# Three-block network with several attention forms, gating and feed-forward layers

A Trainium2 kernel in Tile, and a series of changes to it. Each change is traced through the code, then its result is given.

The network keeps eight [P, S] tiles `X` of 512 tokens in SBUF and updates them through three blocks. In `mla`, the part the changes touch, four rounds of two heads each compute scores on TensorE into PSUM tiles of role "sc", an exponential with row maximum and row sum on ScalarE and VectorE, and then transposes and value matmuls that `later` holds back by two steps. The next pair's `kv`, `q`, `scales` and `keys`, together with output gates, wait in `self.fillers`, and each of a round's eight `self.fill()` calls pops one if any is left. Tiles come from tagged pools: "t", "g", "q" and "s" in SBUF, `raw`, `wh` and `wl` for weights, and PSUM roles such as "ms". Data dependences and slot grants in first-write order per tag order the engines.

## The inputs

The reference program's inputs, by name, type and shape:

~~~text
x: float32 [1, 512, 1024]
p: float32 [1, 1, 512, 256]
rel_bias: float32 [32, 4]
norm_mix_g: float32 [1, 1024]
w_in: float32 [1, 1024, 5640]
b_if: float32 [1, 8]
m_conv_w: float32 [1, 4, 1024]
m_conv_b: float32 [1, 1024]
m_norm_g: float32 [1, 512]
da_lambda: float32 [1, 4, 64]
da_norm_g: float32 [1, 512]
w_br_m: float32 [1, 512, 1024]
w_br_d: float32 [1, 512, 1024]
w_out: float32 [1, 1024, 1024]
norm_ffn_g: float32 [1, 1024]
w_up: float32 [1, 1024, 5632]
ffn_conv_w: float32 [1, 3, 5632]
ffn_conv_b: float32 [1, 5632]
w_down: float32 [1, 2816, 1024]
norm_ple_g: float32 [1, 1024]
w_ple_gate: float32 [1, 1024, 1024]
w_ple: float32 [1, 256, 1024]
norm_final_g: float32 [1024]
l0_norm_2: float32 [1024]
l0_w_in_2: float32 [1024, 4096]
l0_w_out_2: float32 [1024, 1024]
l1_norm_2: float32 [1024]
l1_w_in_2: float32 [1024, 1472]
l1_q_a_norm_2: float32 [256]
l1_w_uq_2: float32 [256, 1536]
l1_kv_a_norm_2: float32 [128]
l1_w_ukv_2: float32 [128, 2048]
l1_q_head_norm_2: float32 [192]
l1_k_head_norm_2: float32 [192]
l1_w_out_2: float32 [1024, 1024]
l2_norm_2: float32 [1024]
l2_w_in_2: float32 [1024, 2560]
l2_q_head_norm_2: float32 [64]
l2_k_head_norm_2: float32 [64]
l2_sinks_2: float32 [16]
l2_w_out_2: float32 [1024, 1024]
l3_norm_2: float32 [1024]
l3_w_in_2: float32 [1024, 4096]
l3_w_out_2: float32 [1024, 1024]
c_3: float32 [1, 1024]
w_ada_3: float32 [1, 1024, 9216]
b_ada_3: float32 [1, 9216]
norm_pre_g_3: float32 [1, 3, 1024]
norm_post_g_3: float32 [1, 3, 1024]
ffn_w_gate_3: float32 [1, 2, 1024, 2816]
ffn_w_up_3: float32 [1, 2, 1024, 2816]
ffn_w_down_3: float32 [1, 2, 2816, 1024]
w_in_3: float32 [1, 1024, 2568]
sgu_ln_g_3: float32 [1, 512]
sgu_ln_b_3: float32 [1, 512]
sgu_w_3: float32 [1, 8, 128, 128]
sgu_b_3: float32 [1, 8, 128]
fox_b_f_3: float32 [1, 8]
gnorm_a_g_3: float32 [1, 512]
gnorm_b_g_3: float32 [1, 512]
w_out_3: float32 [1, 1024, 1024]
~~~

## The kernel

This version passes the check below. Parts that the changes do not touch are left out, as marked.

~~~python
import math
from contextlib import ExitStack
import numpy as np
import concourse.bass as bass
import concourse.tile as tile
from concourse import mybir
from concourse._compat import with_exitstack
F32 = mybir.dt.float32
F32R = mybir.dt.float32r
BF = mybir.dt.bfloat16
AF = mybir.ActivationFunctionType
ALU = mybir.AluOpType
AX = mybir.AxisListType
P = 128
S = 512
D = 1024
NB = S // P
ALL = slice(0, S)
HALVES = (slice(0, S // 2), slice(S // 2, S))
ROWS = (slice(0, 64), slice(64, P))
EPS = 1e-6
NEG = -1e30
FF = 2816
NF = FF // P
def _units(w, g):
    k, n = w.shape
    kc = k // P
    return w.reshape(kc, P, n // g, g).transpose(2, 1, 0, 3).reshape(n // g, P, kc * g)
def _cols(v):
    return v.reshape(-1, P).T
def _pad_cols(w, places, width=P):
    out = np.zeros((w.shape[0], width), w.dtype)
    at = 0
    for start, n in places:
        out[:, start:start + n] = w[:, at:at + n]
        at += n
    return out
def _pairs(a, b):
    k = a.shape[0]
    n = a.shape[1] // P
    return np.stack([a.reshape(k, n, P), b.reshape(k, n, P)], axis=2).reshape(k, 2 * n * P)
def _tok(w):
    a, b = _units(w[:512], 256), _units(w[512:], 256)
    return np.stack([a, b], axis=1).reshape(-1, P, 1024)
def _down(w):
    big, small = [], []
    for h in range(2):
        r = w[h * 1408:(h + 1) * 1408]
        big.append(_tok(r[:1024]))
        small.append(_units(r[1024:], 256))
    return np.concatenate(big), np.concatenate(small)
# ... lines 52 to 86 left out
_CONST = ["ident", "anti", "mask_t", "mask_q", "mask_sb", "ntri", "swap"]
_VEC = [
# ... lines 89 to 94 left out
_VOFF = {}
# ... lines 96 to 99 left out
NV = _o
def layout(i):
    f = np.float32
    A = {k: np.asarray(v) for k, v in i.items()}
# ... lines 104 to 196 left out
    return {k: np.ascontiguousarray(v) for k, v in r.items()}
def idle():
    pass
class Norm:
    def __init__(self, net, gain, n=D, square_scale=None, split=True):
        self.net, self.gain, self.n, self.sq_scale = net, gain, n, square_scale
        self.x, self.acc, self.cols, self.split = [], None, None, split
# ... lines 204 to 225 left out
    def rstd(self, sl=ALL):
        net = self.net
        n = (sl.stop - sl.start) // P
        ps = net.colsum(self.acc, sl) if self.cols is None else self.cols[:, :n]
        self.cols = None
        return net.rpow(net.ms_eps(ps, self.n, n), n)
    def stats(self):
        rc = self.rstd()
        return self.net.bcast([rc[:, j:j + 1] for j in range(NB)]), rc
    def rows(self, sl, role):
        rc = self.rstd(sl)
        return self.net.bcast_ps([rc[:, j:j + 1] for j in range((sl.stop - sl.start) // P)], role)
class Net:
    def __init__(self, ctx, tc, d):
        self.tc, self.nc, self.d = tc, tc.nc, d
        nc = self.nc
        pool = lambda name, bufs, **k: ctx.enter_context(tc.tile_pool(name=name, bufs=bufs, **k))
# ... lines 243 to 291 left out
    def const(self, shape, dt, tag):
        return self.cp.tile(shape, dt, tag=tag, name=tag)
    def v(self, name, k=0):
        o, _ = _VOFF[name]
        return self.vec[:, o + k:o + k + 1]
    def t(self, dt=F32, name="t"):
        return self.tp.tile([P, S], dt, tag="t", name=name)
    def g(self, dt=F32, name="g"):
        return self.gp.tile([P, S], dt, tag="g", name=name)
    def q(self, dt=F32, name="q"):
        return self.qp.tile([P, S], dt, tag="q", name=name)
    def s(self, n=16, name="s"):
        return self.sp.tile([P, 32], F32, tag="s", name=name)[:, :n]
    def psm(self, name="pm"):
        self.turns = (self.turns + 1) % 5
        if self.wide and self.turns < 2:
            return self.psa(name, "sc")
        return self.pm.tile([P, S], F32, tag="pm", name=name)
    def psa(self, name, role="ms"):
        return self.pa[role].tile([P, S], F32, tag=role, name=name)
    def fill(self, n=1):
        for _ in range(n):
            if self.fillers:
                self.fillers.pop(0)()
    def fill_all(self):
        self.fill(len(self.fillers))
    def background(self, n=1):
        for _ in range(n):
            if self.bg:
                self.bg.pop(0)()
    def split(self, src):
        nc = self.nc
        h, l = self.t(F32R, "hi"), self.t(F32R, "lo")
        nc.scalar.copy(h, src)
        nc.vector.tensor_tensor(l, src, h.bitcast(F32), ALU.subtract)
        return h, l
    def split_scaled(self, src, g):
        nc = self.nc
        h, l = self.t(F32R, "hi"), self.t(F32R, "lo")
        nc.scalar.activation(h, src, AF.Identity, bias=0.0, scale=g)
        nc.vector.scalar_tensor_tensor(l, src, g, h.bitcast(F32), ALU.mult, ALU.subtract)
        return h, l
    def load(self, name, u, kc, g):
        nc = self.nc
        n = kc * g
        raw = self.rawp.tile([P, 1024], F32, tag="raw", name="raw")
        nc.sync.dma_start(raw[:, :n], self.d[name][u])
        wh = self.whp.tile([P, 1024], F32R, tag="wh", name="wh")
        wl = self.wlp.tile([P, 1024], F32R, tag="wl", name="wl")
# ... lines 341 to 369 left out
    def prefetch(self, pieces):
        self.loaded.update(((name, i), self.load(name, i, 8, P)) for name, i in pieces)
# ... lines 372 to 378 left out
    def prepare(self, first, w, table=None):
        if table:
            with self.tc.issue_after(self.last.ins):
                self.nc.scalar.preload_act_table_set(table)
        w.extend(self.load(name, i, 8, P) for name, i in first)
# ... lines 384 to 393 left out
    def out_units(self, units, x, evac, held=0, turn=None, ahead=None, skip=0):
        def part(w, j, c, o, sl, n):
            wj, kc = w
            xs = [(h[:, sl], l[:, sl]) for h, l in x[4 * j:4 * j + kc]]
            self.mm(o, wj, c * P, xs, start=j == 0, stop=j == n - 1)
        def load(piece):
            name, i, kc = piece
            return self.load(name, i, kc, 256), kc
        n = len(units) - held
        two = range(skip, skip + 2) if n - skip >= 2 else range(0)
        if two:
            J = len(units[skip])
# ... lines 406 to 440 left out
    def down_units(self, name, half):
        return [[(name, 2 * (4 * half + u), 4), (name, 2 * (4 * half + u) + 1, 4), (name + "s", 4 * half + u, 3)] for u in range(4)]
# ... lines 443 to 457 left out
    def sums(self, out, sq, c, n, first, last=True):
        sel = self.ones[:, 0:1] if n == 1 else self.selq
        for j in range(NB):
            self.nc.tensor.matmul(out[:, 4 * j + c:4 * j + c + n], sq[:, j * P:(j + 1) * P], sel, start=first and j == 0, stop=last, skip_group_check=True)
    def rpow(self, ms, n, name="rc"):
        r = self.s(n, name)
        self.nc.gpsimd.tensor_tensor(r, ms, self.nhalf[:, :n], ALU.pow)
        return r
    def ms_eps(self, ps, n, width):
        m = self.s(width, "ms")
        self.nc.vector.tensor_scalar(m, ps, 1.0 / n, EPS, ALU.mult, ALU.add)
        return m
    def bcast_ps(self, cols, role="ms"):
        ps = self.psa("bc", role)
        for j, col in enumerate(cols):
            self.nc.tensor.matmul(ps[:, j * P:(j + 1) * P], col.to_broadcast([P, P]), self.ident, start=True, stop=True)
        return ps
    def bcast(self, cols, name="rB"):
        ps = self.bcast_ps(cols)
        b = self.t(F32, name)
        self.nc.vector.tensor_copy(b, ps)
        return b
    def tile_stats(self, tiles, n):
        m = Norm(self, None, n, split=False)
        for k, x in enumerate(tiles):
            m.add(k, x)
        return m
    def sig_gate(self, ps, rb, out):
        self.nc.vector.tensor_tensor(out, ps, rb, ALU.mult)
        self.nc.scalar.activation(out, out, AF.Tanh, bias=0.0, scale=0.5)
    def scaled(self, name, n, f, tag):
        o = _VOFF[name][0]
        r = self.const([P, n], F32, tag)
        self.nc.vector.tensor_scalar(r, self.vec[:, o:o + n], f, None, ALU.mult)
        return r
    def load_x(self, k, ordered=False):
        t = self.t(F32, "X")
        ins = self.nc.sync.dma_start(t, self.d["x"][k * P:(k + 1) * P])
        if ordered:
            self.last = self.tc.keep_in_program_order(ins)
        return t
    def block1(self, third):
# ... lines 500 to 522 left out
        ig, fg, zero, lf = self.t(F32, "ig"), self.t(F32, "fg"), self.t(F32, "zero"), []
        def gates():
            nc.scalar.activation(ig[0:4], iff[0:4], AF.Identity, bias=self.v("bif")[0:4], scale=1.0)
            nc.scalar.activation(fg[0:4], iff[32:36], AF.Identity, bias=self.v("bif")[32:36], scale=1.0)
            lf.append(self.log1p_exp(fg, 4))
        def stabilizer():
            lf.append(self.log_sigmoid(fg, lf.pop(), 4))
            nc.vector.memset(zero[0:4], 0.0)
            nc.vector.tensor_tensor_scan(m[0:4], lf[0][0:4], ig[0:4], 0.0, add, ALU.max)
            nc.scalar.activation(em[0:4], m[0:4], AF.Exp, bias=0.0, scale=-1.0)
        def decays(sb):
            o = sb * P
            G = self.t(F32, "G")
# ... lines 536 to 543 left out
        def columns():
            ps = self.psa("cps")
            with self.tc.issue_after(self.pe.ins):
                for sb, c in enumerate(cc):
                    nc.tensor.transpose(ps[:, 4 * sb:4 * sb + 4], c[0:4, 0:P], self.ident[0:4, 0:4])
            nc.vector.tensor_copy(ccol, ps[:, 0:16])
# ... lines 550 to 613 left out
        def branch_gate(i):
            ps = self.proj("w1_g", i, xg)
            th = self.g(F32, "ga")
            self.sig_gate(ps, rb, th)
            tha.append(th)
        def branch_m(u):
            for i, ps in self.proj_pairs("w_br_m", hm, [u]):
                nc.vector.scalar_tensor_tensor(tha[i], tha[i], 1.0, ps, add, mult)
# ... lines 622 to 626 left out
        def branch_gate_d(i):
            ps = self.proj("w1_g", 8 + i, xg)
            th = self.t(F32, "gb")
            self.sig_gate(ps, rb, th)
            thb.append(th)
# ... lines 632 to 653 left out
    def log_sigmoid(self, x, a, n):
        r = self.t(F32, "lsr")
        self.nc.vector.scalar_tensor_tensor(r[0:n], x[0:n], 0.0, a[0:n], ALU.min, ALU.subtract)
        return r
# ... lines 658 to 672 left out
    def mlstm(self, q, k, v, R, ccol):
# ... lines 674 to 677 left out
        for h in range(4):
            num = self.psa("num", "po")
            for sb in range(NB):
# ... lines 681 to 686 left out
                nc.scalar.activation(dt[:, o:], pd[:, o:], AF.Exp, bias=ccol[:, 4 * sb + h:4 * sb + h + 1], scale=1.0)
                ps = self.psa("sT", "sc")
                nc.tensor.matmul(ps[:, o:], k[h][:, o:o + P], q[h][:, o:], start=True, stop=True)
                nc.vector.scalar_tensor_tensor(dt[:, o:], ps[:, o:], scale, dt[:, o:], ALU.mult, ALU.mult)
# ... lines 691 to 694 left out
            n = self.t(F32, "num")
            nc.scalar.copy(n, num)
            nums.append(n)
        return den, nums
    def da_tables(self):
# ... lines 700 to 702 left out
        scr = self.dp.tile([4, 640], F32, tag="t5s", name="t5s")
        for a in range(2):
            sl = slice(a * 320, (a + 1) * 320)
            oh = self.t(F32, "oh")
            nc.sync.dma_start(oh[0:64, 0:320], d["t5"][:, sl])
            ps = self.psa("t5")
            nc.tensor.matmul(ps[0:4, 0:320], rel[0:64, 0:4], oh[0:64, 0:320], start=True, stop=True)
            rows = self.t(F32, "t5r")
            nc.vector.tensor_copy(rows[0:4, 0:320], ps[0:4, 0:320])
            nc.sync.dma_start(scr[:, sl], rows[0:4, 0:320])
        lm = self.t(F32, "lm")
        nc.sync.dma_start(lm[:, 0:256], d["dlam"].to_broadcast([P, 256]))
        e = self.s(4, "lam")
        for a in range(2):
            nc.vector.tensor_tensor_reduce(lm[:, 256 + 64 * a:320 + 64 * a], lm[:, 128 * a:128 * a + 64], lm[:, 128 * a + 64:128 * a + 128], 1.0, 0.0, ALU.mult, ALU.add, e[:, a:a + 1])
        nc.scalar.activation(e[:, 0:2], e[:, 0:2], AF.Exp)
        nlam = self.const([P, 1], F32, "nlam")
        nc.vector.scalar_tensor_tensor(nlam, e[:, 1:2], -(0.8 - 0.6), e[:, 0:1], ALU.add, ALU.subtract)
        return scr, nlam
    def da_bias(self, scr, h):
# ... lines 723 to 725 left out
        nc.sync.dma_start(rev, bass.AP(row.tensor, row.offset, [[1, P], [1, S]]))
        ps = self.psa("unrev")
        nc.tensor.matmul(ps, self.c["anti"], rev, start=True, stop=True)
        b = self.t(F32, "bt")
        nc.scalar.copy(b, ps)
        return b
    def diff_attention(self, dq, dk, dv, scr, nlam):
# ... lines 733 to 737 left out
        def apply(p, qb, h):
            if qb == NB - 1:
                po.append(self.psa("dao", "po"))
            aT = self.transposed(p, qb)
            for kb in range(qb + 1):
                nc.tensor.matmul(po[h][:, qb * P:P * (qb + 1)], dv[kb][:, h * P:(h + 1) * P], aT[:, kb * P:(kb + 1) * P], start=kb == 0, stop=kb == qb)
            if qb > 0:
                return
            y = self.t(F32, "dao")
            nc.scalar.copy(y, po[h])
            sq = self.q(F32, "sq")
            nc.scalar.activation(sq, po[h], AF.Square)
            self.side.append(lambda: stats(y, sq, h))
        def stats(y, sq, h):
            ms = self.s(4, "ms")
            nc.vector.scalar_tensor_tensor(ms, self.colsum(sq), 1.0 / P, esum[:, 4 * h:4 * h + 4], mult, add)
            r = self.rpow(ms, 4)
            self.side.append(lambda: normed(y, r, h))
        def normed(y, r, h):
            bps = self.bcast_ps([r[:, j:j + 1] for j in range(NB)])
            nc.vector.scalar_tensor_tensor(y, y, gd[:, h:h + 1], bps, mult, mult)
            hd.append(self.split(y))
        for h in range(4):
            bt = self.da_bias(scr, h)
            for qb in range(NB - 1, -1, -1):
                n = P * (qb + 1)
                prob = []
                f = self.s(8, "dac")
                sc = [self.psa("das", "sc") for _ in ROWS]
                for ps, r in zip(sc, ROWS):
                    nc.tensor.matmul(ps[:, :n], dq[h][r, qb * P:n], dk[h][r, :n], start=True, stop=True)
                for a, ps in enumerate(sc):
# ... lines 770 to 784 left out
    def transposed(self, p, qb):
        nc = self.nc
        n = P * (qb + 1)
        ps = self.psa("tr", "tr")
        for kb in range(qb + 1):
            nc.tensor.transpose(ps[:, kb * P:(kb + 1) * P], p[:, kb * P:(kb + 1) * P], self.ident)
        aT = self.t(F32, "aT")
        nc.scalar.copy(aT[:, :n], ps[:, :n])
        return aT
    def ffn1(self, norm):
# ... lines 795 to 799 left out
        for half in range(2):
            prod = []
            for i in range(11 * half, 11 * half + 11):
# ... lines 803 to 814 left out
                nc.vector.tensor_tensor(ys[0], ys[0], ys[1], mult)
                prod.append(self.split(ys[0]))
            if half == 1:
                self.pt = []
                for k in range(2):
                    p = self.t(F32, "p")
                    nc.sync.dma_start(p, self.d["p"][k * P:(k + 1) * P])
                    self.pt.append(self.split(p))
            def evac(i, ps, sl, half=half):
                nc.vector.tensor_tensor(self.X[i], ps, self.X[i], add)
                if half == 1:
                    nxt.add(i, self.X[i])
            self.out_units(self.down_units("w_dn1", half), prod, evac)
        return nxt
    def ple(self, norm):
# ... lines 830 to 833 left out
        for u in range(2):
            w = self.load("w_ple", u, 2, 512)
            for c in range(4):
                ps = self.psm()
                self.mm(ps, w, c * P, self.pt)
                e = self.g(F32, "pe")
                nc.scalar.copy(e, ps)
                pe.append(e)
        rb, _ = norm.stats()
# ... lines 843 to 845 left out
        nxt = Norm(self, lambda k: gg[:, k:k + 1])
        nx2 = Norm(self, None, square_scale=lambda k: self.v("norm_final", k), split=False)
        for i in range(8):
            ps = self.proj("w_pleg", i, xg)
# ... lines 850 to 856 left out
    def final_norm(self, na, nb):
# ... lines 858 to 860 left out
        pb = self.colsum(nb.acc)
        mb = self.s(NB, "mb")
        nc.vector.scalar_tensor_tensor(mb, pb, 1.0 / D, r1, mult, mult)
        nc.vector.tensor_tensor(mb, mb, r1, mult)
        nc.vector.tensor_scalar(mb, mb, EPS, None, add)
        rc = self.rpow(mb, NB)
        nc.vector.tensor_tensor(rc, rc, r1, mult)
        rb = self.bcast([rc[:, j:j + 1] for j in range(NB)])
        r1b = self.bcast([r1[:, j:j + 1] for j in range(NB)])
        for k in range(8):
            nc.vector.scalar_tensor_tensor(self.X[k], self.X[k], self.v("norm_final", k), r1b, mult, mult)
        return rb, rc
    def gated(self, o, g):
# ... lines 874 to 877 left out
        nc.vector.tensor_tensor(o, o, th, ALU.mult)
        return self.split(o)
    def out_half(self, name, y, norm=None):
        for i in range(8):
            ps = self.proj(name, i, y)
            self.nc.vector.scalar_tensor_tensor(self.X[i], ps, 0.5, self.X[i], ALU.mult, ALU.add)
            if norm is not None:
                norm.add(i, self.X[i])
# ... lines 886 to 898 left out
    def stick_breaking(self, xg, rb, rc, norm):
# ... lines 900 to 905 left out
        def group(grp):
# ... lines 907 to 916 left out
            def values():
                vt.extend(self.t(F32, "svt") for _ in range(2))
                def evac(ps, tp):
                    for b in range(2):
                        tb = 2 * tp + b
                        nc.scalar.activation(vt[tp][:, b * 256:(b + 1) * 256], ps[:, b * 256:(b + 1) * 256], AF.Identity, bias=0.0, scale=rc[:, tb:tb + 1])
                self.tok_major("w_l0v", grp, xg, evac)
            work = [lambda c=c, a=a: qk(c, a) for c in range(2) for a in range(2)] + [values]
            return work, (q, k, vt)
        def gate(i):
            ps = self.proj("w_l0g", i, xg)
            y = self.g(F32, "gr")
            nc.vector.tensor_tensor(y, ps, rb, mult)
            g.append(y)
        work, cur = group(0)
        for f in work:
            f()
        for grp in range(4):
            if grp < 3:
                self.fillers, nxt = group(grp + 1)
            else:
                self.fillers = [lambda i=i: gate(i) for i in range(8)]
            for c in range(2):
                o[2 * grp + c] = self.t(F32, "sbo")
            for c in range(2):
                last = self.sb_pair(*cur, c, o[2 * grp + c], pre)
            self.fill_all()
            cur = nxt
        with self.tc.issue_after(last.ins):
            y = [self.gated(o[i], g[i]) for i in range(8)]
        self.out_half("w_l0o", y, norm)
    def sb_pair(self, q, k, vt, c, out, pre):
        nc = self.nc
        place = {(1, 0): (0, 0), (3, 0): (0, 384), (1, 1): (1, 0), (3, 1): (1, 384), (2, 0): (2, 0), (2, 1): (2, 256), (0, 0): (3, 0), (0, 1): (4, 0)}
        bank = {(1, 0): (0, 0), (3, 0): (0, 384), (1, 1): (1, 0), (3, 1): (1, 384), (2, 0): (2, 0), (2, 1): (3, 0), (0, 0): (4, 0), (0, 1): (5, 0)}
        parts = [[(0, slice(0, S))], [(1, slice(0, S))], [(2, slice(0, 256)), (3, slice(256, S))], [(4, slice(0, S))], [(5, slice(0, S))]]
        roles = ["sc", "sc", "tr", "ms", "sc", "sc"]
        sp, hi, lo, pr = ([None] * 5 for _ in range(4))
        z = [None] * 6
        reg = lambda tiles, sb, par: tiles[place[sb, par][0]][:, place[sb, par][1]:place[sb, par][1] + S - sb * P]
        zreg = lambda sb, par: z[bank[sb, par][0]][:, bank[sb, par][1]:bank[sb, par][1] + S - sb * P]
        width = lambda sl: slice(0, sl.stop - sl.start)
        po, last = None, None
        for tiles, blocks in (((0, 1, 2), (1, 2, 3)), ((3, 4), (0,))):
            for t in tiles:
                for b, _ in parts[t]:
                    z[b] = self.psa("z", roles[b])
            for sb in blocks:
                for par, r in enumerate(ROWS):
                    nc.tensor.matmul(zreg(sb, par), k[c][r, sb * P:(sb + 1) * P], q[c][r, sb * P:], start=sb < 3, stop=False, skip_group_check=True)
            for t in tiles:
                for sb, par in [m for m in place if place[m][0] == t]:
                    nc.tensor.matmul(zreg(sb, par)[:, 0:P], self.bf["ident"], self.bf["mask_sb"], start=False, stop=False, skip_group_check=True)
                e = self.t(F32, "sbe")
                with self.tc.issue_after(pre.ins):
# ... lines 972 to 977 left out
                sp[t] = e
                hi[t], lo[t] = self.split(e)
            self.fill(2)
            for t in tiles:
# ... lines 982 to 996 left out
            if po is None:
                po = self.psa("sbo", "po")
            for sb in blocks:
                for par in range(2):
                    col = (sb % 2) * 256 + (2 * c + par) * 64
                    nc.tensor.matmul(po[ROWS[par], sb * P:], vt[sb // 2][:, col:col + 64], reg(pr, sb, par), start=sb == 1, stop=sb == 0, skip_group_check=True)
        nc.vector.tensor_copy(out, po)
        return last
    def mla(self, norm, third):
        nc, d = self.nc, self.d
        mult, add = ALU.mult, ALU.add
        xg = norm.x
        cos, sin = self.t(F32, "cos"), self.t(F32, "sin")
        nc.sync.dma_start(cos, d["cs_tab"][:, 0:S])
        nc.sync.dma_start(sin, d["cs_tab"][:, S:2 * S])
        rb, rc = norm.stats()
        lat = {}
        def latent(i):
            ps = self.proj("w_l1", i, xg)
            lat[i] = self.t(F32, "lat")
            nc.vector.tensor_tensor(lat[i], ps, rb, mult)
# ... lines 1018 to 1020 left out
        latent(1)
        rkb = self.bcast([rk[:, j:j + 1] for j in range(NB)])
        nc.vector.scalar_tensor_tensor(kvl, kvl, self.v("kv_a"), rkb, mult, mult)
        kvs = [self.split(kvl)]
        latent(3)
        ql, kpe = [lat[0], lat[1]], lat[3]
        vq = self.ms_eps(self.colsum(self.tile_stats(ql, 256).acc), 256, NB)
        qs = [self.split_scaled(ql[k], self.v("q_a", k)) for k in range(2)]
        sq = self.q(F32, "sq")
        nc.scalar.activation(sq, kpe, AF.Square)
        nc.vector.memset(sq[64:128], 0.0)
        kcol = self.colsum(sq)
        mulc, addc = self.const([P, 16], F32, "mulc"), self.const([P, 16], F32, "addc")
        for j in range(NB):
            kc, qc = slice(4 * j, 4 * j + 2), slice(4 * j + 2, 4 * j + 4)
            nc.vector.memset(mulc[:, kc], 1.0 / 192)
            nc.vector.memset(mulc[:, qc], 1.0)
            nc.vector.tensor_scalar(addc[:, kc], kcol[:, j:j + 1].to_broadcast([P, 2]), 1.0 / 192, EPS, mult, add)
            nc.vector.tensor_scalar(addc[:, qc], vq[:, j:j + 1].to_broadcast([P, 2]), 192 * EPS, None, mult)
        gqk = self.const([P, 1], F32, "gqk")
        nc.vector.tensor_tensor(gqk, self.v("qh_n"), self.v("kh_n"), mult)
        g, o = [], []
        def gate(i):
            ps = self.proj("w_l1", 4 + i, xg)
            y = self.g(F32, "gr")
            nc.vector.tensor_tensor(y, ps, rb, mult)
            g.append(y)
        def pair(c):
            r = {}
            def kv():
                w = self.load("w_ukv", c, 1, 512)
                r["sums"], r["k"], r["q"], r["v"] = self.psa("sums"), [], [], []
                for par in range(2):
                    ps = self.psm()
                    self.mm(ps, w, par * P, kvs)
                    y = self.t(F32, "kn")
                    nc.scalar.copy(y, ps)
                    sq = self.q(F32, "sq")
                    nc.scalar.activation(sq, ps, AF.Square)
                    self.sums(r["sums"], sq, par, 1, par == 0)
                    r["k"].append(y)
                for tp in range(2):
                    ps = self.psm()
                    for b in range(2):
                        self.mm_tok(ps[:, b * 256:(b + 1) * 256], kvs, 2 * tp + b, w, 256, 256)
                    y = self.t(F32, "mv")
                    nc.vector.tensor_copy(y, ps)
                    r["v"].append(y)
            def q():
                w = self.load("w_uq", c, 2, 384)
                for i in (2, 0, 1):
                    ps = self.psm()
                    self.mm(ps, w, i * P, qs)
                    y = self.t(F32, "qn")
                    nc.vector.tensor_copy(y, ps)
                    sq = self.q(F32, "sq")
                    nc.scalar.activation(sq, ps, AF.Square)
                    self.sums(r["sums"], sq, 2 + i % 2, 1 + i // 2, False, i < 2)
                    r["q"].append(y)
                qr = self.rope(r["q"].pop(0), self.v("qh_r"), cos, sin)
                r["qr"] = []
                for own, other in (ROWS, ROWS[::-1]):
                    y = self.t(F32R, "qs")
                    nc.scalar.copy(y[own], qr[own])
                    nc.vector.tensor_tensor(y[other], qr[own], y[own].bitcast(F32), ALU.subtract)
                    r["qr"].append(y)
            def scales():
                m = self.s(16, "ms")
                nc.vector.tensor_tensor(m, r["sums"][:, 0:16], mulc, mult)
                nc.vector.tensor_tensor(m, m, addc, add)
                r["rs"] = self.rpow(m, 16)
            def keys():
                rs = r["rs"]
                r["kr"] = []
                for par in range(2):
                    b = self.bcast_ps([rs[:, 4 * j + par:4 * j + par + 1] for j in range(NB)])
                    nc.vector.scalar_tensor_tensor(r["k"][par], r["k"][par], gqk, b, mult, mult)
                    y = self.q(F32, "krc")
                    nc.vector.tensor_tensor(y, kr, b, mult)
                    w = (self.whp, self.wlp)[par].tile([P, 1024], F32R, tag=("wh", "wl")[par], name="krs")
                    h, l = w[:, 0:S], w[:, S:2 * S]
                    nc.scalar.copy(h, y)
                    nc.vector.tensor_tensor(l, y, h.bitcast(F32), ALU.subtract)
                    r["kr"].append((h, l))
            return [kv, q, scales, keys], r
        po = []
        def apply(p, qb, par, cur):
            if qb == NB - 1:
                po.append(self.psa("mlo", "po"))
            aT = self.transposed(p, qb)
            for kb in range(qb + 1):
                v = cur["v"][kb // 2][:, (kb % 2) * 256 + par * P:(kb % 2) * 256 + par * P + P]
                nc.tensor.matmul(po[-1][:, qb * P:P * (qb + 1)], v, aT[:, kb * P:(kb + 1) * P], start=kb == 0, stop=kb == qb)
            if qb == 0:
                o.append(self.t(F32, "mlo"))
                nc.scalar.copy(o[-1], po[-1])
        work, cur = pair(0)
        gates = [lambda i=i: gate(i) for i in range(8)]
        gates[0]()
        kr = self.rope(kpe, self.v("kh_r"), cos, sin)
        for f in (work[0], gates[1], work[1], work[2], gates[2], work[3]):
            f()
        for c in range(4):
            nxt = None
            if c < 3:
                work, nxt = pair(c + 1)
                self.fillers += work
            self.fillers += [gates[3:4], gates[4:5], [], [idle] * 4 + [gates[5]] + [idle] * 3 + gates[6:]][c]
            for par in range(2):
                for qb in range(NB - 1, -1, -1):
                    n = P * (qb + 1)
                    ps = self.psa("mls", "sc")
                    nc.tensor.matmul(ps[:, :n], cur["q"][par][:, qb * P:n], cur["k"][par][:, :n], start=True, stop=False)
                    for kr_part in cur["kr"][par]:
                        nc.tensor.matmul(ps[:, :n], cur["qr"][par][:, qb * P:n], kr_part[:, :n], start=False, stop=False)
                    nc.tensor.matmul(ps[:, qb * P:n], self.bf["ident"], self.bf["mask_q"], start=False, stop=True)
                    mx = self.s(4, "mx")
                    nc.vector.tensor_reduce(mx[:, 0:1], ps[:, :n], AX.X, ALU.max)
                    sc = cur["rs"][:, 4 * qb + 2 + par:4 * qb + 3 + par]
                    nc.vector.tensor_scalar(mx[:, 1:2], mx[:, 0:1], sc, -1.0, mult, mult)
                    p = self.t(F32, "p")
                    nc.scalar.activation(p[:, :n], ps[:, :n], AF.Exp, bias=mx[:, 1:2], scale=sc, accum_out=mx[:, 2:3])
                    nc.vector.reciprocal(mx[:, 3:4], mx[:, 2:3])
                    nc.vector.tensor_scalar(p[:, :n], p[:, :n], mx[:, 3:4], None, mult)
                    self.fill()
                    self.later(lambda p=p, qb=qb, par=par, cur=cur: apply(p, qb, par, cur), 2)
            if c < 3:
                self.fill_all()
            cur = nxt
        self.flush()
        self.fill_all()
        y = [self.gated(o[i], g[i]) for i in range(8)]
        nxt = Norm(self, None, split=False)
        xn, w = [], []
        first = [("w_gu0", i) for i in range(4)] if third else []
        if third:
            self.ada_finish()
        def evac(i, ps, sl):
            X = self.X[i][:, sl]
            self.dve = nc.vector.scalar_tensor_tensor(X, ps, 0.5, X, mult, add)
            if third:
                nxt.add(i, self.X[i], sl)
        self.out_units([[("w_l1o", 2 * u + j, 4) for j in range(2)] for u in range(4)], y, evac, 2,
                       lambda th: self.enter(0, nxt, th, xn) if third else None,
                       lambda: self.prepare(first, w, "silu_and_others"))
        if third:
            self.wide = True
            self.lead(first, xn, w)
        return xn
    def rope(self, x, g, cos, sin):
        nc = self.nc
        nc.vector.tensor_scalar(x, x, g, None, ALU.mult)
        ps = self.psa("swap")
        nc.tensor.matmul(ps, self.c["swap"], x, start=True, stop=True)
        a = self.q(F32, "ropea")
        nc.vector.tensor_tensor(a, ps, sin, ALU.mult)
        o = self.t(F32, "ropeo")
        nc.vector.tensor_tensor(o, x, cos, ALU.mult)
        nc.vector.tensor_tensor(o, o, a, ALU.add)
        return o
    def ada_init(self):
        nc, d = self.nc, self.d
        cb = self.const([P, D], F32, "cb")
        nc.sync.dma_start(cb, d["c3"].to_broadcast([P, D]))
        for a in range(2):
            th, c = self.q(F32, "cth"), cb[:, a * S:(a + 1) * S]
# ... lines 1187 to 1189 left out
        def step(i):
            w = self.rawp.tile([P, D], F32, tag="raw", name="adaw")
            nc.sync.dma_start(w, d["w_ada"][i])
            nc.vector.tensor_tensor_reduce(w, w, cb, 0.5, 0.0, ALU.mult, ALU.add, mod[:, i:i + 1])
        self.bg = [lambda i=i: step(i) for i in range(72)]
        self.mod = mod
    def ada_finish(self):
# ... lines 1197 to 1204 left out
        for s in range(3):
            b = 24 * s
            sl = slice(8 * s, 8 * s + 8)
            nc.vector.scalar_tensor_tensor(self.A3[:, sl], self.modb[:, b + 8:b + 16], 1.0, self.vec[:, oa + 8 * s:oa + 8 * s + 8], ALU.add, ALU.mult)
            nc.vector.scalar_tensor_tensor(self.P3[:, sl], self.modb[:, b + 16:b + 24], 1.0, self.vec[:, op + 8 * s:op + 8 * s + 8], ALU.add, ALU.mult)
            if s != 1:
                nc.vector.tensor_scalar(self.P3[:, sl], self.P3[:, sl], 0.5, None, ALU.mult)
    def modulated(self, s, rb, x, sl):
        nc = self.nc
        for k in range(8):
            h, l = x[k]
            y = self.yp.tile([P, S // 2], F32, tag="y", name="y")
            nc.vector.scalar_tensor_tensor(y, self.X[k][:, sl], self.A3[:, 8 * s + k:8 * s + k + 1], rb, ALU.mult, ALU.mult)
            sh = self.modb[:, 24 * s + k:24 * s + k + 1]
            nc.scalar.activation(h[:, sl], y, AF.Identity, bias=sh, scale=1.0)
            nc.vector.scalar_tensor_tensor(l[:, sl], y, sh, h[:, sl].bitcast(F32), ALU.add, ALU.subtract)
    def turn(self, s, H, hn, th, nxt, x, done):
        nc, sl = self.nc, HALVES[th]
# ... lines 1223 to 1237 left out
    def enter(self, s, norm, th, x):
        sl = HALVES[th]
        rows = norm.rows(sl, ("tr", "po")[th])[:, :S // 2]
        if th == 0:
            x.append(rows)
            return
        rows = [x.pop(), rows]
        x.extend((self.t(F32R, "hi"), self.t(F32R, "lo")) for _ in range(8))
        for r, sl in zip(rows, HALVES):
            self.modulated(s, r, x, sl)
    def swiglu(self, s, idx, x, first=(), done=None):
        nc = self.nc
        self.wide = True
        hn = Norm(self, None, split=False)
        nxt = Norm(self, None, split=False) if done is None else None
        xn, w = [], []
        H = []
        for half in range(2):
            prod = []
            self.wide = True
            for i in range(11 * half, 11 * half + 11):
# ... lines 1259 to 1262 left out
                nc.vector.tensor_tensor(g, g, pu, ALU.mult)
                prod.append(self.split(g))
            units = self.down_units(f"w_dn3{idx}", half)
            self.wide = False
            if half == 0:
                def evac(i, ps, sl):
                    h = self.g(F32, "H")
                    nc.scalar.copy(h, ps)
                    H.append(h)
                self.out_units(units, prod, evac)
            else:
                def evac(i, ps, sl):
                    nc.vector.tensor_tensor(H[i][:, sl], ps, H[i][:, sl], ALU.add)
                    hn.add(i, H[i], sl)
# ... lines 1277 to 1290 left out
    def hybrid(self, x, first):
        nc, d = self.nc, self.d
        mult, add, sub = ALU.mult, ALU.add, ALU.subtract
        ps = self.proj("w3_f", 0, x)
        f = self.t(F32, "ff")
# ... lines 1296 to 1303 left out
        def group(grp):
            q, k, vt = [], [], []
            def qk(i):
# ... lines 1307 to 1311 left out
                else:
                    nc.scalar.copy(y, ps)
                    k.append(y)
            def values():
                vt.extend(self.t(F32, "fvt") for _ in range(2))
                self.tok_major("w3_v", grp, x, lambda ps, tp: nc.scalar.copy(vt[tp], ps))
            return [lambda i=i: qk(i) for i in range(4)] + [values], (q, k, vt)
        sv, sw, ya = [], [], []
        na, nb = (Norm(self, None, S, split=False) for _ in range(2))
        bt = self.t(F32, "sgb")
        xm = [None] * 8
        def sgu_values(u):
            if u == 0:
                sv.extend(self.t(F32, "sv") for _ in range(NB))
            def evac(ps, tp):
                g = self.gelu2(ps)
                for b in range(2):
                    nc.vector.scalar_tensor_tensor(sv[2 * tp + b][:, u * 256:(u + 1) * 256], g[:, b * 256:(b + 1) * 256], 1.0, ps[:, b * 256:(b + 1) * 256], add, mult)
            self.tok_major("w3_sv", u, x, evac)
        def sgu_norm():
# ... lines 1332 to 1337 left out
            for h in range(8):
                nc.sync.dma_start(bt[64 * (h % 2):64 * (h % 2) + 64, h // 2 * P:(h // 2 + 1) * P], d["sgu_b"][h:h + 1, :].to_broadcast([64, P]))
            for tb in range(NB):
                st = self.s(6, "bst")
                nc.vector.bn_stats(st, sv[tb])
# ... lines 1343 to 1347 left out
                nc.scalar.activation(sv[tb], sv[tb], AF.Identity, bias=mv[:, 2:3], scale=mv[:, 3:4])
            ws = self.psa("sgw")
            for h in range(8):
                nc.tensor.matmul(ws[64 * (h % 2):64 * (h % 2) + 64, h // 2 * P:(h // 2 + 1) * P], self.ones[:, 0:64], sw[h // 4][:, h % 4, :], start=True, stop=True)
# ... lines 1352 to 1354 left out
        def sgu_out(i):
            ps = self.proj("w3_u", i, x)
            y = self.t(F32, "u")
            nc.vector.scalar_tensor_tensor(y, self.gelu2(ps), 1.0, ps, add, mult)
            pg = self.psa("sgu")
            for n in range(NB):
                for par in range(2):
                    h = 2 * i + par
                    nc.tensor.matmul(pg[64 * par:64 * par + 64, n * P:(n + 1) * P], sv[n][:, h * 64:(h + 1) * 64], sw[h // 4][:, h % 4, :], start=True, stop=True)
            gt = self.q(F32, "gt")
            nc.vector.scalar_tensor_tensor(gt.rearrange("p (n i) -> p n i", n=NB), pg.rearrange("p (n i) -> p n i", n=NB), self.v("ln_g", i),
                                           bt[:, i * P:(i + 1) * P].unsqueeze(1).to_broadcast([P, NB, P]), mult, add)
            nc.vector.scalar_tensor_tensor(y, y, 0.5, gt, mult, mult)
            ya.append(y)
            na.add(i, y)
        def branch_rstd(norm):
            norm.rc = norm.rstd()
        def branch(name, norm, ys, at):
            rb = self.bcast([norm.rc[:, j:j + 1] for j in range(NB)])
            for k in range(4):
                nc.vector.scalar_tensor_tensor(ys[k], ys[k], self.v(name, k), rb, mult, mult)
                xm[at + k] = self.split(ys[k])
        cb = []
        def cumb(h):
            ps = self.psa("cumb")
            nc.tensor.matmul(ps, self.nident[0:64, h:h + 1].to_broadcast([64, P]), cum[0:64], start=True, stop=True)
            cb.append(self.g(F32, "cumb"))
            nc.scalar.copy(cb[h], ps)
        work, cur = group(0)
        for f in work:
            f()
            for _ in range(2):
                if len(cb) < 8:
                    cumb(len(cb))
        values = [lambda u=u: sgu_values(u) for u in range(2)] + [sgu_norm]
        gates = [lambda i=i: sgu_out(i) for i in range(4)]
        gates += [lambda: branch_rstd(na), lambda: branch("gn_a", na, ya, 0)]
        banks, wa = [], []
        def out_a(u, c):
            if c == 0:
                wa.append(self.load("w3_oa", u, 4, 256))
            banks.append(self.psm())
            self.mm(banks[-1], wa[u], c * P, xm[:4], stop=False)
        work, nxt = group(1)
        self.fillers = values + work
        for c in range(4):
            if c == 2:
                cur = nxt
                self.fill_all()
                self.fillers = [gates[0], idle, gates[1], idle, *gates[2:]]
                self.fillers += [lambda u=u, c=c: out_a(u, c) for u in range(2) for c in range(2)]
            self.fox_pair(cur[0][c % 2], cur[1][c % 2], cur[2], c, c % 2, cb, yb, nb)
        self.wide = True
        self.flush()
        branch_rstd(nb)
        self.fill_all()
        branch("gn_b", nb, yb, 4)
        hn = Norm(self, None, split=False)
        nxt = Norm(self, None, split=False)
        xn, w = [], []
        H = [self.g(F32, "H") for _ in range(8)]
        def evac(i, ps, sl):
            nc.scalar.copy(H[i][:, sl], ps)
            hn.add(i, H[i], sl)
        for u in range(2):
# ... lines 1420 to 1429 left out
    def later(self, f, depth=0):
        self.queue.append(f)
        while len(self.queue) > depth:
            self.step()
    def step(self):
        side, self.side = self.side, []
        if self.queue:
            self.queue.pop(0)()
        for f in side:
            f()
    def flush(self):
        while self.queue or self.side:
            self.step()
            self.fill()
    def fox_pair(self, q, k, vt, c, cl, cum, out, norm):
# ... lines 1445 to 1447 left out
        def apply(ps, qb):
            if not po:
                po.append(self.psa("fxo", "po"))
            aT = [self.transposed(p, qb) for p in ps]
            for kb in range(qb + 1):
                for par, r in enumerate(ROWS):
                    col = (kb % 2) * 256 + (2 * cl + par) * 64
                    nc.tensor.matmul(po[0][r, qb * P:P * (qb + 1)], vt[kb // 2][:, col:col + 64], aT[par][:, kb * P:(kb + 1) * P], start=kb == 0, stop=kb == qb)
            if qb == 0:
                y = self.t(F32, "fxo")
                nc.vector.tensor_copy(y, po[0])
                out.append(y)
                norm.add(c, y)
        for qb in range(NB - 1, -1, -1):
            n = P * (qb + 1)
            sc = [self.psa("fxs", "sc") for _ in ROWS]
            for ps, r in zip(sc, ROWS):
                nc.tensor.matmul(ps[:, :n], q[r, qb * P:n], k[r, :n], start=True, stop=False)
            for ps in sc:
                nc.tensor.matmul(ps[:, qb * P:n], self.bf["ident"], self.bf["mask_q"], start=False, stop=True)
            prob = []
            for par, ps in enumerate(sc):
# ... lines 1470 to 1480 left out
    def block3(self, x, out):
        if x is None:
            self.ada_finish()
            norm, x = Norm(self, None, split=False), []
            for k in range(8):
                norm.add(k, self.X[k])
# ... lines 1487 to 1492 left out
    def store(self, out):
        for k in range(8):
            self.nc.sync.dma_start(out[k * P:(k + 1) * P], self.X[k])
@with_exitstack
def network(ctx: ExitStack, tc: tile.TileContext, d, out, blocks=(1, 2, 3)):
    n = Net(ctx, tc, d)
    norms = x = None
# ... lines 1500 to 1512 left out
def kernel(**inputs):
# ... lines 1514 to 1518 left out
    for name, a in arrays.items():
        d[name] = nc.dram_tensor(f"in_{name}", a.shape, mybir.dt.from_np(a.dtype), kind="ExternalInput").ap()
    out = nc.dram_tensor("out_0", (D, S), F32, kind="ExternalOutput").ap()
    with tile.TileContext(nc) as tc:
        network(tc, d, out)
    r = run_bass_kernel_spmd(nc, [{f"in_{k}": v for k, v in arrays.items()}], core_ids=[0])
    return np.ascontiguousarray(r.results[0]["out_0"].T)[None]
~~~

## The check

Each version is built for the chip and then run in the instruction-level simulator with its race detector on. The run must end, and the outputs must be finite and agree with the reference within bounds. A version can fail by a data race (a PSUM bank conflict among them), a semaphore race, a deadlock, NaN or inf, wrong values, a read of memory that it has not written, or a refusal by the build. The simulator fills memory that was never written with NaN and refuses most reads of bytes that still belong to an earlier tile. Tile gives a tile its slot at its first write; tiles of one tag take their slots in the order in which the code first writes them, while other ready work may be reordered; a deadlock over slots is found when the kernel is built.

## Change 1, to the kernel above

~~~diff
--- before.py
+++ after.py
@@ -1077,13 +1077,7 @@
                     nc.scalar.activation(sq, ps, AF.Square)
                     self.sums(r["sums"], sq, 2 + i % 2, 1 + i // 2, False, i < 2)
                     r["q"].append(y)
-                qr = self.rope(r["q"].pop(0), self.v("qh_r"), cos, sin)
-                r["qr"] = []
-                for own, other in (ROWS, ROWS[::-1]):
-                    y = self.t(F32R, "qs")
-                    nc.scalar.copy(y[own], qr[own])
-                    nc.vector.tensor_tensor(y[other], qr[own], y[own].bitcast(F32), ALU.subtract)
-                    r["qr"].append(y)
+                r["qr"] = self.rope(r["q"].pop(0), self.v("qh_r"), cos, sin)
             def scales():
                 m = self.s(16, "ms")
                 nc.vector.tensor_tensor(m, r["sums"][:, 0:16], mulc, mult)
@@ -1091,17 +1085,15 @@
                 r["rs"] = self.rpow(m, 16)
             def keys():
                 rs = r["rs"]
-                r["kr"] = []
+                bk = self.psa("pbc")
+                for j in range(NB):
+                    for par in range(2):
+                        nc.tensor.matmul(bk[64 * par:64 * par + 64, j * P:(j + 1) * P], rs[:, 4 * j + par:4 * j + par + 1].to_broadcast([P, 64]), self.ident, start=True, stop=True)
+                r["kr"] = self.t(F32, "krc")
+                nc.vector.tensor_tensor(r["kr"], kr, bk, mult)
                 for par in range(2):
                     b = self.bcast_ps([rs[:, 4 * j + par:4 * j + par + 1] for j in range(NB)])
                     nc.vector.scalar_tensor_tensor(r["k"][par], r["k"][par], gqk, b, mult, mult)
-                    y = self.q(F32, "krc")
-                    nc.vector.tensor_tensor(y, kr, b, mult)
-                    w = (self.whp, self.wlp)[par].tile([P, 1024], F32R, tag=("wh", "wl")[par], name="krs")
-                    h, l = w[:, 0:S], w[:, S:2 * S]
-                    nc.scalar.copy(h, y)
-                    nc.vector.tensor_tensor(l, y, h.bitcast(F32), ALU.subtract)
-                    r["kr"].append((h, l))
             return [kv, q, scales, keys], r
         po = []
         def apply(p, qb, par, cur):
@@ -1127,12 +1119,12 @@
                 self.fillers += work
             self.fillers += [gates[3:4], gates[4:5], [], [idle] * 4 + [gates[5]] + [idle] * 3 + gates[6:]][c]
             for par in range(2):
+                rp = slice(64 * par, 64 * par + 64)
                 for qb in range(NB - 1, -1, -1):
                     n = P * (qb + 1)
                     ps = self.psa("mls", "sc")
                     nc.tensor.matmul(ps[:, :n], cur["q"][par][:, qb * P:n], cur["k"][par][:, :n], start=True, stop=False)
-                    for kr_part in cur["kr"][par]:
-                        nc.tensor.matmul(ps[:, :n], cur["qr"][par][:, qb * P:n], kr_part[:, :n], start=False, stop=False)
+                    nc.tensor.matmul(ps[:, :n], cur["qr"][rp, qb * P:n], cur["kr"][rp, :n], start=False, stop=False)
                     nc.tensor.matmul(ps[:, qb * P:n], self.bf["ident"], self.bf["mask_q"], start=False, stop=True)
                     mx = self.s(4, "mx")
                     nc.vector.tensor_reduce(mx[:, 0:1], ps[:, :n], AX.X, ALU.max)
~~~

The rotary score term becomes one F32 matmul over 64 rows per head, with `qr` left unsplit and one `krc` tile scaled through a new PSUM tile `bk`. Two things are to be checked: whether rows `rp` of `cur["qr"]` and `cur["kr"]` hold head `par`'s query, key and scale, and whether tags "t" and "ms" have slots for the longer-lived `ropeo`, `krc` and `bk`.

`r["q"].pop(0)` is the `i = 2` tile with both heads' rotary parts. The kernel above puts head `par`'s high part in `y[own]` and contracts it with the same rows of `kr_part`, so `kr` carries the key in both halves; rows `rp` now meet rows `rp`. A matmul gives `lhsT.T @ rhs` (the Trainium skill, "TensorE: Matmul & The Clock Gate"), so `rs` column `4 * j + par` against `self.ident` fills rows of `par`, token block `j`, with the scale `bcast_ps` gives. The eight blocks are disjoint and none accumulates.

In tag "t", `q` peaks at three `qn` and `ropeo`, 4, where two `qn`, `ropeo` and two `qs` made 5. Beside the current pair's 8 and the next `kn` and `mv`, that is 16 against 17. `ropeo` and `krc` now last through `par` 1, but there 6 current and 8 next tiles, plus the two `mlo` written since `q`, make 16.

In "ms", `scales` has read `sums` before `bk` is written, and in code order `krc` reads `bk` before the first `bcast_ps`, so `keys` holds one bank at a time.

Verdict: it passes the check.

Result: the version passed the check.

## Change 2, to the kernel above

~~~diff
--- before.py
+++ after.py
@@ -1122,10 +1122,10 @@
             f()
         for c in range(4):
             nxt = None
+            self.fillers += [gates[3:4], gates[4:5], [idle], [idle] * 4 + [gates[5]] + [idle] * 3 + gates[6:]][c]
             if c < 3:
                 work, nxt = pair(c + 1)
-                self.fillers += work
-            self.fillers += [gates[3:4], gates[4:5], [], [idle] * 4 + [gates[5]] + [idle] * 3 + gates[6:]][c]
+                self.fillers += [idle] + work
             for par in range(2):
                 for qb in range(NB - 1, -1, -1):
                     n = P * (qb + 1)
~~~

In `mla`, each round's gate fillers are now queued ahead of the next pair's work, with idle fillers inserted before that work. Two things are to be checked: whether `kv`, `q`, `scales` and `keys` all run, in order, before `cur = nxt`, and whether the `wh` and `wl` slots can be granted in the new order of gate loads, pair loads and `krs` tiles.

Each round calls `self.fill()` 2 × 4 = 8 times, and each call pops the front entry, if there is one. Rounds 0 and 1 queue a gate, an `idle` and the four functions of `work`; round 2 queues two `idle` and `work`. That is 6 entries, so `keys` runs on the sixth call, after `kv`, `q` and `scales`, and before `cur = nxt`. Gates 3 and 4 keep their rounds and the last list is unchanged, so `g` fills in index order.

A pair holds one `krs` in `wh` for `par` 0, last read by the fourth score group, and one in `wl` for `par` 1. A load adds one tile to each tag for one filler. The gate on call 1 and `kv` on call 3 make 2 and 2; `q` on call 4 makes 1 and 2; `keys` makes 1 and 2. In the kernel above `kv` already met 2 and 2, and the gate after `keys` met 2 and 3. In tag "t" the next pair's tiles start two calls later, with `q` after the last read of the current `par` 0 `kn`, `qn` and `qs`, which frees three tiles against at most one `mlo` written meanwhile.

Verdict: it passes the check.

Result: the version passed the check.

## Change 3, on top of change 2

~~~diff
--- before.py
+++ after.py
@@ -1122,7 +1122,7 @@
             f()
         for c in range(4):
             nxt = None
-            self.fillers += [gates[3:4], gates[4:5], [idle], [idle] * 4 + [gates[5]] + [idle] * 3 + gates[6:]][c]
+            self.fillers += [[gates[3], gates[4]], gates[5:6], gates[6:7], [idle] * 4 + gates[7:]][c]
             if c < 3:
                 work, nxt = pair(c + 1)
                 self.fillers += [idle] + work
~~~

Gates 4 and 6 move one round earlier and gate 5 two rounds earlier in the `mla` filler lists, leaving only gate 7 in the last round. Two things are to be checked: whether every gate runs once and in index order, so that `g[i]` pairs with `o[i]`, and whether the pools behind `gr`, `raw`, `wh` and `wl` have free slots for the earlier gates beside the live `krs` tiles.

Gates 0 to 2 run before the loop. The lists then give 3 and 4, 5, 6, and 7 in rounds 0 to 3. Their lengths are 2 + 1 + 4 = 7, 6, 6 and 5 against eight `self.fill()` calls, so each list empties in its own round. `gate` appends to `g`, hence `g[i]` is gate `i`, and `keys` still finishes before `cur = nxt`.

Eight `gr` tiles are live before `self.gated(o[i], g[i])` in either order, and no other printed line in the rounds takes `self.g`. A load takes one `raw`, `wh` and `wl` tile for one filler. In round 0 gates 3 and 4, on calls 1 and 2, stand beside one `krs` in each tag: 2 and 2. `kv` on call 4 finds the `par` 0 `krs` read for the last time: 1 and 2. Rounds 1 and 2 reach 2 and 2, and gate 7 on call 5 makes 1 and 2. The version it starts from has the same peak, at `kv` on call 3. `gate` itself writes no "t" tile, and `q` on call 5 of round 0 precedes the first `mlo`.

Verdict: it passes the check.

Result: the version passed the check.
